# A change to a kernel

A Trainium2 kernel in Tile for eight cores. Each change is traced through the code before it is run; then its result is given, and at the end why.

## The inputs

From the reference program:

~~~python
D_MODEL = 1024
BATCH = 1
SEQ = 256
DEPTH = 2
GRID_W = 64
CTX_LEN = 256
HEAD_DIM = 64
NA_HEADS = 8
NA_WIDTH = NA_HEADS * HEAD_DIM
NA_WIN_ROWS = 8
NA_WIN_COLS = 16
NA_QBLOCK_COLS = 16
NA_KBLOCK_COLS = 2 * NA_WIN_COLS
LRU_WIDTH = D_MODEL // 2
LRU_BLOCKS = 8
LRU_BLOCK = LRU_WIDTH // LRU_BLOCKS
LRU_CONV_W = 4
LRU_C = 8.0
MIX_WIDTH = NA_WIDTH + LRU_WIDTH
MIX_IN_WIDTH = 3 * NA_WIDTH + 2 * LRU_WIDTH
FNET_GROUPS = 4
N_EXPERTS = 16
N_EXPERT_GROUPS = 4
EXPERTS_PER_GROUP = N_EXPERTS // N_EXPERT_GROUPS
TOP_K = 2
D_FF_EXPERT = 512
N_EVEN_LAYERS = (DEPTH + 1) // 2
N_ODD_LAYERS = DEPTH // 2
RMS_EPS = 1e-6
MASK_VALUE = -1e30
kernel_name = "hybrid_na_rglru_fnet_grouped_moe"
~~~

## The kernel

This version passes the check below. Parts that the changes do not touch are left out, as marked.

~~~python
import contextlib
import ml_dtypes
import numpy as np
import concourse.bass as bass
from concourse import mybir
BF = mybir.dt.bfloat16
ET = mybir.EngineType
I32 = mybir.dt.int32
CAP = -1
F32 = mybir.dt.float32
AF = mybir.ActivationFunctionType
ALU = mybir.AluOpType
AX = mybir.AxisListType
ALL = ("core_a", "core_b", "hbm")
GROUPS = [list(range(8))]
EPS = 1e-6
MASK = -1e30
def input_shard_spec():
    return {
        "c": (None, ALL),
        "c_ctx": (ALL,),
        "ada_w": (None, ALL, None),
# ... lines 23 to 35 left out
def _consts():
    n = np.arange(256)
    ang = 2.0 * np.pi * ((n[:, None] * n[None, :]) % 256) / 256.0
    dft = np.stack([np.cos(ang) / 16.0, np.sin(ang) / 16.0, -np.sin(ang) / 16.0])
    dft = dft.reshape(3, 2, 128, 256).transpose(2, 0, 1, 3).astype(ml_dtypes.bfloat16)
    ident = np.eye(128, dtype=np.float32)
# ... lines 42 to 45 left out
    m = np.tile(np.where(ok, 0.0, MASK), (2, 4))
# ... lines 47 to 49 left out
def kernel(tc, ins, outs):
# ... lines 51 to 55 left out
    V, S, G, T, Y = nc.vector, nc.scalar, nc.gpsimd, nc.tensor, nc.sync
    def exchange(pairs, **pat):
        with tc.collective(replica_groups=GROUPS, shared_outs=[d for d, _ in pairs], sems=len(pairs)) as cc:
            ns = [cc.remote_dma_broadcast_einops(d, s, remote_sem=r, **pat) for (d, s), r in zip(pairs, cc.sems)]
            for (d, _), r, n in zip(pairs, cc.sems, ns):
                cc.wait_inc(r, n, acquire=[d])
    with tc.sbuf_pool(name="sb", bufs=1) as sb, tc.psum_pool(name="ps", bufs=1) as ps, tc.manual_schedule():
        def tl(name, shape, dt=BF, **kw):
            return sb.tile(shape, dt, name=name, **kw)
        def pt(name, shape, tag, dt=F32, bufs=1):
            return ps.tile(shape, dt, name=name, tag=tag, bufs=bufs)
# ... lines 67 to 69 left out
        S.dma_start(out=cs_raw[:, 0:1], in_=ins["c"].rearrange("o p -> p o"))
        S.dma_start(out=cs_raw[:, 1:2], in_=ins["c_ctx"].rearrange("(p o) -> p o", o=1))
        S.preload_act_table_set("natural_log_exp_and_others")
        ada = [tl("ada0", [128, 6144], tag="ada")]
        Y.dma_start(out=ada[0][:, 0:2048], in_=ins["ada_w"][0, :, 0:2048])
        xin = tl("xin", [128, 4, 1024], tag="xin")
        win = tl("win", [128, 8, 5, 64], tag="win")
        wsrc = ins["mix_w_in"][0].rearrange("(k p) (c h e) -> p k c h e", p=128, c=5, h=8)
        def load_x(i, nm):
            Y.dma_start(out=xin[:, 2 * i:2 * i + 2, :], in_=ins[nm][0].rearrange("(t p) d -> p t d", p=128))
        def load_win(c):
            sc = (0, 1, 3, 2, 4)[c]
            Y.dma_start(out=win[:, :, c, :], in_=wsrc[:, :, sc, bass.ds(pid, 1), :])
# ... lines 83 to 90 left out
        ident, flip, maskt = cm[:, 0:128], cm[:, 128:256], cm[:, 256:512]
# ... lines 92 to 95 left out
        G.dma_start(out=ident, in_=cm_d[:, 0:128])
        G.dma_start(out=aux_r[0:96, :], in_=ins["ada_b"].rearrange("l (q p) -> (l q) p", p=128))
        G.dma_start(out=aux_r[96:112, :], in_=ins["norm_mix"].rearrange("l (q p) -> (l q) p", p=128))
        G.dma_start(out=aux_r[112:128, :], in_=ins["norm_ffn"].rearrange("l (q p) -> (l q) p", p=128))
        G.dma_start(out=lrow[0:4], in_=bass.AP(ins["lru_conv_w"], 0, [[64, 4], [0, 2], [1, 64]]))
        G.dma_start(out=lrow[4:5], in_=bass.AP(ins["lru_conv_b"], 0, [[0, 1], [0, 2], [1, 64]]))
        G.dma_start(out=lrow[5:6], in_=bass.AP(ins["lru_gate_r_b"], 0, [[0, 1], [64, 2], [1, 64]]))
        G.dma_start(out=lrow[6:7], in_=bass.AP(ins["lru_gate_i_b"], 0, [[0, 1], [64, 2], [1, 64]]))
# ... lines 104 to 123 left out
        xo_r = tl("xo_r", [32, 1024], tag="xo_r")
# ... lines 125 to 127 left out
        wg, wu, wd = [], [], []
# ... lines 129 to 133 left out
        dft = tl("dft", [128, 3, 2, 256])
        iota1 = tl("iota1", [128, 1], F32)
        iotar = tl("iotar", [128, 1], I32)
        def load_gu(l):
            for e in range(2):
                for w, nm in ((wg, "moe_w_gate"), (wu, "moe_w_up")):
                    for k in range(8):
                        Y.dma_start(out=w[l][:, e, k], in_=ins[nm][l, e, k * 128:(k + 1) * 128, :])
        def load_d(l):
            for e in range(2):
                for k in range(4):
                    for a in range(2):
                        Y.dma_start(out=wd[l][:, e, k, 512 * a:512 * a + 512], in_=ins["moe_w_down"][l, e, k * 128:(k + 1) * 128, 512 * a:512 * a + 512])
        def load_fnet():
            for k in range(4):
                Y.dma_start(out=fw[:, 2 * k:2 * k + 2], in_=ins["fnet_w_out"][0, k * 256:(k + 1) * 256, :].rearrange("(k p) c -> p k c", p=128))
            for d in range(3):
                Y.dma_start(out=dft[:, d], in_=dft_d[:, d, :, :])
        def after_pool(t):
            G.memset(t, 0.0)
        ones = tl("ones", [128, 128])
        V.memset(ones[:], 1.0)
        wsink = tl("wsink", [128, 512])
        V.memset(wsink[:], 0.0)
        def warm(n, tile, N=256):
            for _ in range(n):
                T.matmul(tile, ones[:], wsink[:, 0:N], start=True, stop=True)
# ... lines 161 to 193 left out
        G.memset(win[0:1, 0, 3, 0:1], 0.0)
        cc1.wait_inc(cc1.sems[0], n1, acquire=[mr1[:]])
        open1.__exit__(None, None, None)
        late_loads()
# ... lines 198 to 200 left out
        xT = tl("xT", [128, 2, 8, 256], tag="xT")
        junk = tl("junk", [128, 2, 1024], tag="pnj")
        def tr_x(i, h):
            tp = pt("tp", [128, 4, 256], "c", BF, 2)
            for k in range(4):
                for t in range(2):
                    T.transpose(tp[:, k, t * 128:(t + 1) * 128], xin[:, 2 * i + t, (4 * h + k) * 128:(4 * h + k + 1) * 128], ident)
            return tp
        def stats(i):
            s2 = slice(2 * i, 2 * i + 2)
            S.activation(msx[:, s2], ssx[:, s2], AF.Ln, scale=1.0 / 1024, bias=epsb[:, 0:1])
            S.activation(rsx[:, s2], msx[:, s2], AF.Exp, scale=-0.5)
# ... lines 213 to 233 left out
        wL = tl("wL", [128, 8, 5, 64], tag="wL")
        wC = tl("wC", [128, 8, 3, 64])
        wlo = tl("wlo", [128, 8, 3, 64], tag="wlo")
        def abc(s, n):
            return A0[:, :, s:s + 1].broadcast_to([128, 8, n])
        def flat(a):
            return a.rearrange("p c e -> p (c e)")
# ... lines 241 to 301 left out
        def ctx_hi(t):
            for k in range(8):
                T.matmul(qp[2 + t][:, 64:256], xT[:, 1, k, t * 128:(t + 1) * 128], flat(wC[:, k]), start=(k == 0), stop=False)
        def ctx_lo(t):
            for k in range(8):
                T.matmul(qp[2 + t][:, 64:128], xT[:, 1, k, t * 128:(t + 1) * 128], wlo[:, k, 2], start=False, stop=(k == 7))
# ... lines 308 to 320 left out
        def conv_in(s):
            xbT[s] = pt(f"xbT{s}", [128, 256], "ec"[s], bufs=1 + s)
            for u in range(2):
                x = qx[:, (1 - s) * 2 + u, 128:192]
                T.transpose(xbT[s][0:64, u * 128:u * 128 + 128], x, identf[:])
                T.transpose(xbT[s][64:128, 128 - u * 128:256 - u * 128], x, identf[:, ::-1])
# ... lines 327 to 331 left out
        md2 = tl("md2", [128, 10, 8], F32)
        Am = tl("Am", [128, 3, 8], F32)
        def ada_mm(l, q0, nq):
            m2 = pt("m2", [128, 48, 2], "a")
            for q in range(nq):
                T.matmul(m2[:, q, :], ada[l][:, (q0 + q) * 128:(q0 + q + 1) * 128], cs[:, 0:4:2], start=True, stop=True)
            return m2
        def ada_sum(mr, nq, r0):
            dst = md2[:, r0:r0 + nq // 8, :].rearrange("p a b -> p (a b)")
            V.tensor_reduce(dst, mr[:].rearrange("p r f -> p f r"), AX.X, ALU.add)
            V.tensor_tensor(dst, dst, aux[:, 16 + r0 * 8:16 + r0 * 8 + nq], ALU.add)
        def am(i, q, g0):
            V.scalar_tensor_tensor(Am[:, i, :], md2[:, q, :], 1.0, aux[:, g0:g0 + 8], ALU.add, ALU.mult)
# ... lines 345 to 352 left out
        S.activation(ssf, ssf, AF.Ln, scale=1.0 / 64, bias=epsb[:, 0:1])
        S.activation(rsf, ssf, AF.Exp, scale=-0.5)
# ... lines 355 to 369 left out
        def dup(i, lo):
            return qx[:, 2 * i:2 * i + 2, lo:lo + 64].unsqueeze(2).broadcast_to([128, 2, 2, 64])
        def rbc(i, a):
            return rs[:, 2 * i:2 * i + 2, a:a + 1].unsqueeze(3).broadcast_to([128, 2, 2, 64])
# ... lines 374 to 399 left out
        KH = tl("KH", [128, 512])
        KL = tl("KL", [64, 512])
        QS = tl("QS", [128, 256])
# ... lines 403 to 418 left out
        PT = tl("PT", [128, 4, 2, 128])
# ... lines 420 to 441 left out
        wz = pt("wz", [128, 512], "c", bufs=2)
# ... lines 443 to 460 left out
        for k in range(8):
            T.transpose(xop[:, k, :], xo_r[:, k * 128:(k + 1) * 128], ident[0:32, 0:32])
        xres = tl("xres", [128, 8, 32], F32)
        mixs = tl("mixs", [128, 256])
        op = pt("op", [64, 256], "e")
        for kk in range(4):
            T.matmul(op[:], vb[:, kk, :], PT[:, kk].rearrange("p t q -> p (t q)"), start=(kk == 0), stop=(kk == 3))
        wz = pt("wz", [128, 512], "a")
        warm(5, wz[:], 512)
        S.copy(mixs[0:64, :], op[:])
        S.copy(xres[:], xop[:])
        yy = tl("yy", [64, 256], F32)
        V.tensor_tensor(yy[:], hh[0:64, 256:512], hh[64:128, 511:255:-1], ALU.add)
        V.tensor_tensor(mixs[64:128, :], yy[:], gel[:], ALU.mult)
        Bm = (1, 4, 7)
        G.iota(iotar[:], pattern=[[0, 1]], base=1, channel_multiplier=1)
        G.tensor_copy(iota1[:], iotar[:])
        rwf = tl("rwf", [128, 8, 16], F32)
        G.tensor_copy(rwf[:], rw[:])
        sq = tl("sq", [128, 8, 32])
        pieces = ((0, 4), (4, 6), (6, 8))
        def part(t, a, b):
            return t[:, 256 * a:256 * b].rearrange("p (s m t) -> p s m t", s=8, t=32)
        def pair(t, mp):
            a, b = [p for p in pieces if p[0] <= 2 * mp < p[1]][0]
            return part(t, a, b)[:, :, 2 * mp - a:2 * mp - a + 2, :].rearrange("p s m t -> p m s t")
        def evict_blocks(produce, yb, tags="bb"):
            for mp in range(4):
                yp = pt("yp", [128, 2, 256], tags[mp % 2], bufs=2)
                for j in range(2):
                    produce(2 * mp + j, yp[:, j, :])
                (S.copy if mp % 2 else V.tensor_copy)(pair(yb, mp), yp[:].rearrange("p m (s t) -> p m s t", s=8))
        def new_yb():
            return tl("yb", [128, 2048], tag="wL")
        def reduce_update(yb, gate, fill=None, busy=True, add=None):
            yr = tl("yr", [128, 2048], tag="yr")
            exchange([tuple(part(t, a, b).rearrange("p s m t -> p s (m t)") for t in (yr, yb)) for a, b in pieces], rearrange="R p S f -> S p R f")
            if fill:
                fill()
            zsb = pt("zsb", [128, 512], "c", bufs=2)
            warm(6 if busy else 4, zsb[:], 512)
            for a, b in pieces:
                n = b - a
                zs = pt("zs", [128, n, 32], "c", bufs=2)
                src = part(yr, a, b).rearrange("p s m t -> p s (m t)")
                for r in range(8):
                    T.matmul(zs[:].rearrange("p m t -> p (m t)"), ident, src[:, r], start=(r == 0), stop=(r == 7))
                tz = tl("tz", [128, n, 32], F32, tag="tz", bufs=2)
                V.tensor_tensor(tz[:], zs[:], gate[:, a:b].unsqueeze(2).broadcast_to([128, n, 32]), ALU.mult)
                if add:
                    add(a, b, tz[:], xres[:, a:b, :])
                else:
                    V.tensor_tensor(xres[:, a:b, :], tz[:], xres[:, a:b, :], ALU.add)
        def norm(l_i, warmups=6, split=True):
            xa = tl("xa", [128, 8, 32], F32, tag="xa")
            for a, c in pieces if split else ((0, 8),):
                b = slice(a, c)
                S.activation(sq[:, b, :], xres[:, b, :], AF.Square)
                V.tensor_tensor(xa[:, b], xres[:, b], Am[:, l_i, b].unsqueeze(2).broadcast_to([128, c - a, 32]), ALU.mult)
            sp_ = pt("sp_", [128, 256], "a")
            warm(warmups, sp_[:])
            for k in range(8):
                T.matmul(sp_[:, 0:32], ones[:], sq[:, k, :], start=(k == 0), stop=(k == 7))
            rt = tl("rt", [128, 32], F32, tag="rt")
            S.activation(rt[:], sp_[:, 0:32], AF.Ln, scale=1.0 / 1024, bias=epsb[:, 0:1])
            S.activation(rt[:], rt[:], AF.Exp, scale=-0.5)
            return xa, rt
        def finish_h(l_i, xa, rt, E=V):
            hl = tl("hl", [128, 2, 128], tag="hl", bufs=2)
            bm = md2[:, Bm[l_i], :].unsqueeze(2).broadcast_to([128, 8, 32])
            hx = tl("hx", [128, 8, 32], F32, tag="hx")
            for h in range(2):
                b = slice(4 * h, 4 * h + 4)
                E.tensor_tensor(hx[:, b], xa[:, b], rt[:].unsqueeze(1).broadcast_to([128, 4, 32]), ALU.mult)
                E.tensor_tensor(hl[:, h].rearrange("p (t k) -> p k t", k=4), hx[:, b], bm[:, b], ALU.add)
            return hl
        def send(cc, i, d, s, **pat):
            n = cc.remote_dma_broadcast_einops(d, s, remote_sem=cc.sems[i], **pat)
            cc.wait_inc(cc.sems[i], n, acquire=[d])
        def view(hall):
            return lambda k, t: hall[:, k // 4, slice(0, 8) if t is None else slice(4 * t, 4 * t + 4)].rearrange("p r (t k) -> p (r t) k", k=4)[:, :, k % 4]
        def router_bias_term(l_i):
            bmx = tl("bmx", [128, 8, 32], F32, tag="hx")
            G.tensor_copy(bmx[:], md2[:, Bm[l_i], :].unsqueeze(2).broadcast_to([128, 8, 32]))
            lp = pt("lpb", [32, 16], "a")
            for k in range(8):
                T.matmul(lp[:], bmx[:, k, :], rwf[:, k, :], start=(k == 0), stop=(k == 7))
            lb = tl("lb", [32, 16], F32, tag="lb")
            S.copy(lb[:], lp[:])
            return lb
        def rt_(name, shape, dt=F32):
            return tl("r_" + name, shape, dt, tag="r_" + name)
        def moe(l, fills=None, add=None):
            l_i = 2 * l
            xa, rt = norm(l_i, split=(l == 0))
            lp = pt("lp", [32, 16], "e")
            for k in range(8):
                T.matmul(lp[:], xa[:, k, :], rwf[:, k, :], start=(k == 0), stop=(k == 7))
            rj = rt_("j", [32, 32])
            rc = rt_("c", [32, 1])
            V.scalar_tensor_tensor(rj[:], rt[0:32, :], 1.0, identf[0:32, 0:32], ALU.mult, ALU.mult, accum_out=rc[:, 0:1])
            s_ = rt_("s", [32, 16])
            V.scalar_tensor_tensor(s_[:], lp[:], rc[:, 0:1], lbs[l][:], ALU.mult, ALU.add)
            S.activation(s_[:], s_[:], AF.Exp, scale=-1.0)
            hl = finish_h(l_i, xa, rt, G)
            S.preload_act_table(AF.Silu)
            if fills:
                fills[0]()
            else:
                wz = pt("wz", [128, 512], "c", bufs=2)
                warm(8, wz[:], 512)
            hall = tl("hall", [128, 2, 8, 128], tag="xT")
            gr = tl("gr", [32, 8, 2], tag="gr", bufs=2)
            mr = tl("mr", [32, 8, 1], F32, tag="mr", bufs=2)
            with tc.collective(replica_groups=GROUPS, shared_outs=[hall[:, 0], hall[:, 1], mr[:], gr[:]], sems=4) as cc:
                for h in range(2):
                    send(cc, h, hall[:, h], hl[:, h], repeat="R p f -> S p R f")
                V.tensor_scalar(s_[:], s_[:], 1.0, None, ALU.add)
                V.reciprocal(s_[:], s_[:])
                sel = rt_("sel", [32, 16])
                V.tensor_tensor(sel[:], s_[:], rb[:], ALU.add)
                s5 = sel[:].rearrange("p (q c) -> p q c", c=2)
                hi = rt_("hi", [32, 8])
                su = rt_("su", [32, 8])
                V.tensor_reduce(hi[:], s5, AX.X, ALU.max)
                V.tensor_reduce(su[:], s5, AX.X, ALU.add)
                hp = rt_("hp", [32, 4])
                sx = rt_("sx", [32, 4])
                V.tensor_reduce(hp[:], hi[:].rearrange("p (g c) -> p g c", c=2), AX.X, ALU.add)
                V.tensor_reduce(sx[:], su[:].rearrange("p (g c) -> p g c", c=2), AX.X, ALU.max)
                gs = rt_("gs", [32, 4])
                V.tensor_tensor(gs[:], hp[:], sx[:], ALU.max)
                gm = rt_("gm", [32, 1])
                V.tensor_reduce(gm[:], gs[:], AX.X, ALU.max)
                mk = rt_("mk", [32, 4])
                V.tensor_scalar(mk[:], gs[:], gm[:, 0:1], 1.0, ALU.is_ge, ALU.subtract)
                msel = rt_("msel", [32, 16])
                V.scalar_tensor_tensor(
                    msel[:].rearrange("p (g c) -> p g c", c=4), mk[:].unsqueeze(2).broadcast_to([32, 4, 4]), 1e30,
                    sel[:].rearrange("p (g c) -> p g c", c=4), ALU.mult, ALU.add)
                top = rt_("top", [32, 8])
                V.max(top[:], msel[:])
                h2 = rt_("h2", [32, 8])
                V.tensor_reduce(h2[:], msel[:].rearrange("p (q c) -> p q c", c=2), AX.X, ALU.max)
                m8 = rt_("m8", [32, 8, 1])
                V.tensor_scalar(m8[:, :, 0], h2[:], top[:, 1:2], None, ALU.is_ge)
                send(cc, 2, mr[:], m8[:], rearrange="R p S f -> S p R f")
                gt = rt_("gt", [32, 16])
                den = rt_("den", [32, 1])
                V.scalar_tensor_tensor(gt[:], msel[:], top[:, 1:2], s_[:], ALU.is_ge, ALU.mult, accum_out=den[:, 0:1])
                V.reciprocal(den[:], den[:])
                gb_ = rt_("gb", [32, 8, 2], BF)
                V.tensor_scalar(gb_[:].rearrange("p s e -> p (s e)"), gt[:], den[:, 0:1], None, ALU.mult)
                send(cc, 3, gr[:], gb_[:], rearrange="R p S f -> S p R f")
                after_pool(wd[l][0:1, 0, 0, 0:1])
                load_d(l)
                if l == 0:
                    load_gu(1)
            hk = view(hall)
            mb = tl("mb", [128, 4, 1024], tag="xin")
            htok = mb[:, 0:2]
            idb = ident[0:32, 0:32].unsqueeze(1).broadcast_to([32, 8, 32])
            exm = rt_("exm", [32, 8, 32], BF)
            V.tensor_tensor(exm[:], mr[:].broadcast_to([32, 8, 32]), idb, ALU.mult)
            tps = []
            for t in range(2):
                tp = pt("htp", [128, 8, 128], "c", BF, 2)
                for k in range(8):
                    T.transpose(tp[:, k, :], hk(k, t), ident)
                tps.append(tp)
            S.copy(htok[:, 1].rearrange("p (k d) -> p k d", k=8), tps[1][:])
            row = pt("row", [128, 256], "e")
            warm(2, row[:])
            T.matmul(row[:], ones[0:32, :], exm[:].rearrange("p r t -> p (r t)"), start=True, stop=True)
            if fills:
                fills[1]()
                exchange([(mrb[:], msb[:, 1])], repeat="R p f -> S p R f")
                fills[2]()
            else:
                wz = pt("wz", [128, 512], "c", bufs=2)
                warm(5, wz[:], 512)
            exg = rt_("exg", [32, 2, 8, 32], BF)
            for e in range(2):
                G.tensor_tensor(exg[:, e], gr[:, :, e].unsqueeze(2).broadcast_to([32, 8, 32]), idb, ALU.mult)
            cum = tl("cum", [128, 256], F32, tag="th0")
            V.tensor_tensor_scan(cum[:], onesf[:, 0:1].broadcast_to([128, 256]), row[:], 0.0, ALU.mult, ALU.add)
            cnt = tl("cnt", [1, 1], I32, tag="cnt", bufs=2)
            S.copy(cnt[:], cum[0:1, 255:256])
            slot = tl("slot", [128, 256], tag="slot")
            V.scalar_tensor_tensor(slot[:], cum[:], iota1[:, 0:1], row[:], ALU.is_equal, ALU.mult)
            V.tensor_copy(htok[:, 0].rearrange("p (k d) -> p k d", k=8), tps[0][:])
            stp = pt("stp", [128, 2, 128], "b", BF, 2)
            for t in range(2):
                T.transpose(stp[:, t, :], slot[:, 128 * t:128 * t + 128], ident)
            wz = pt("wz", [128, 512], "d", bufs=2)
            warm(2, wz[:], 512)
            tok = tl("tok", [128, 2, 128], tag="tok")
            S.copy(tok[:], stp[:])
            rv = nc.values_load(cnt[0:1, 0:1], engines=[ET.PE, ET.Activation, ET.DVE, ET.Pool, ET.SP],
                                skip_runtime_bounds_check_because="only compared, never used as an address")
            yb = new_yb()
            with tc.If(rv < CAP + 1) as cmp:
                sparse(l, mb, slot, tok, exg, yb)
            with cmp.Else():
                dense(l, hk, exg, yb, mb[:, 0:2])
            S.preload_act_table_set("natural_log_exp_and_others")
            if l == 0:
                wd.append(tl("wd1", [128, 2, 4, 1024], tag="wg0"))
            reduce_update(yb, md2[:, (3, 9)[l], :], None if l else fill0, add=add)
        def gate_rows(exg):
            grow = pt("grow", [128, 2, 256], "a")
            T.matmul(grow[:].rearrange("p e t -> p (e t)"), ones[0:32, :], exg[:].rearrange("p e r t -> p (e r t)"), start=True, stop=True)
            return grow
        def sparse(l, mb, slot, tok, exg, yb):
            htok = mb[:, 0:2]
            xg = mb[:, 2].rearrange("p (k s) -> p k s", k=8)
            for j in range(4):
                xp = pt("xgp", [128, 2, 128], "db"[j // 2], bufs=2)
                for k in range(2):
                    for t in range(2):
                        T.matmul(xp[:, k, :], htok[:, t, (2 * j + k) * 128:(2 * j + k + 1) * 128], tok[:, t, :], start=(t == 0), stop=(t == 1))
                if j % 2:
                    S.copy(xg[:, 2 * j:2 * j + 2, :], xp[:])
                else:
                    V.tensor_copy(xg[:, 2 * j:2 * j + 2, :], xp[:])
            act = tl("act_s", [128, 8, 128], tag="PT")
            aus = []
            gsl = rt_("gsl", [128, 2])
            gj = tl("gj", [128, 256], F32, tag="cum2")
            gd = tl("gd", [128, 2, 128], tag="gd")
            gw = None
            def gated(i):
                V.tensor_tensor(act[:, 2 * i:2 * i + 2, :], aus[i][:], gw[:, i // 2, :].unsqueeze(1).broadcast_to([128, 2, 128]), ALU.mult)
            for i in range(4):
                e, f0 = i // 2, 2 * (i % 2)
                gu = pt("gus", [128, 2, 2, 128], "c", bufs=2)
                for f in range(2):
                    for j, w in enumerate((wg[l], wu[l])):
                        for k in range(8):
                            T.matmul(gu[:, f, j, :], w[:, e, k, (f0 + f) * 128:(f0 + f + 1) * 128], xg[:, k, :], start=(k == 0), stop=(k == 7))
                sl = tl("sls", [128, 2, 128], F32, tag="sl", bufs=2)
                S.activation(sl[:], gu[:, :, 0, :], AF.Silu)
                au = tl(f"aus{i}", [128, 2, 128], F32, tag="aus", bufs=2)
                V.tensor_tensor(au[:], gu[:, :, 1, :], sl[:], ALU.mult)
                aus.append(au)
                if i == 0:
                    grow = gate_rows(exg)
                    for x in range(2):
                        V.scalar_tensor_tensor(gj[:], slot[:], 1.0, grow[:, x, :], ALU.mult, ALU.mult, accum_out=gsl[:, x:x + 1])
                    V.tensor_tensor(gd[:], ident.unsqueeze(1).broadcast_to([128, 2, 128]), gsl[:].unsqueeze(2).broadcast_to([128, 2, 128]), ALU.mult)
                elif i == 1:
                    gw = pt("gw", [128, 2, 128], "e")
                    T.matmul(gw[:].rearrange("p e s -> p (e s)"), ones[:], gd[:].rearrange("p e s -> p (e s)"), start=True, stop=True)
                    gated(0)
                    gated(1)
                else:
                    gated(i)
            ys = mb[:, 3]
            yq = [pt(f"ysp{q}", [128, 256], "dc"[q // 2], bufs=2) for q in range(4)]
            def down(q, e):
                for i in range(4 * e, 4 * e + 4):
                    T.matmul(yq[q][:], act[:, i, :], wd[l][:, e, i % 4, 256 * q:256 * q + 256], start=(i == 0), stop=(i == 7))
            def take(q):
                (S.copy if q % 2 else V.tensor_copy)(ys[:, 256 * q:256 * q + 256], yq[q][:])
            def scatter(q):
                yp = pt("yp", [128, 2, 256], "b", bufs=2)
                for j in range(2):
                    T.matmul(yp[:, j, :], ys[:, 256 * q + 128 * j:256 * q + 128 * j + 128], slot[:], start=True, stop=True)
                (V.tensor_copy if q in (1, 2) else S.copy)(pair(yb, q), yp[:].rearrange("p m (s t) -> p m s t", s=8))
            for q in range(4):
                down(q, 0)
            down(0, 1)
            take(0)
            down(1, 1)
            take(1)
            scatter(0)
            down(2, 1)
            take(2)
            scatter(1)
            down(3, 1)
            take(3)
            scatter(2)
            scatter(3)
        def dense(l, hk, exg, yb, tmp):
            gsr = tl("gsr", [128, 2, 256], tag="cum2")
            S.copy(gsr[:], gate_rows(exg)[:])
            act = tl("act", [128, 2, 4, 256], tag="qx")
            with tc.For_i(0, 2) as e:
                with tc.For_i(0, 4) as f:
                    gu = pt("gu", [128, 2, 256], "d", bufs=2)
                    for i, w in enumerate((wg[l], wu[l])):
                        for k in range(8):
                            wk = w[:, bass.ds(e, 1), k, bass.ds(f * 128, 128)].rearrange("p o f -> p (o f)")
                            T.matmul(gu[:, i, :], wk, hk(k, None), start=(k == 0), stop=(k == 7))
                    sl = tl("sl", [128, 256], F32, tag="sl", bufs=2)
                    S.activation(sl[:], gu[:, 0, :], AF.Silu)
                    au = tl("au", [128, 256], F32, tag="aus", bufs=2)
                    V.tensor_tensor(au[:], gu[:, 1, :], sl[:], ALU.mult)
                    ge = gsr[:, bass.ds(e, 1), :].rearrange("p o t -> p (o t)")
                    V.tensor_tensor(act[:, bass.ds(e, 1), bass.ds(f, 1), :].rearrange("p a o t -> p (a o t)"), au[:], ge, ALU.mult)
            tmp = tmp.rearrange("p a d -> p (a d)").rearrange("p (m t) -> p m t", t=256)
            with tc.For_i(0, 8) as m:
                yp = pt("ypd", [128, 256], "b", bufs=2)
                for i in range(8):
                    T.matmul(yp[:], wd[l][:, i // 4, i % 4, bass.ds(m * 128, 128)], act[:, i // 4, i % 4, :], start=(i == 0), stop=(i == 7))
                V.tensor_copy(tmp[:, bass.ds(m, 1), :].rearrange("p o t -> p (o t)"), yp[:])
            for q in range(4):
                V.tensor_copy(pair(yb, q), tmp[:, 2 * q:2 * q + 2, :].rearrange("p m (s t) -> p m s t", s=8))
        MM = tl("MM", [128, 8, 2, 128], tag="win")
        gf = tl("gf", [128, 1], F32)
        def spectrum(k0, k1):
            for k in range(k0, k1):
                g, at = k // 2, k % 2
                mp = pt("mp", [128, 2, 128], "d", bufs=2)
                for ci in range(2):
                    for bt in range(2):
                        T.matmul(mp[:, ci, :], dft[:, ci, bt, at * 128:at * 128 + 128], fw[:, g * 2 + bt, :], start=(bt == 0), stop=(bt == 1))
                S.copy(MM[:, k], mp[:])
        def fill0():
            ada_sum(mrb, 48, 4)
            am(1, 5, 104)
            am(2, 8, 120)
            V.tensor_copy(gf[:], md2[:, 6, bass.ds(pidv, 1)])
        S.preload_act_table_set("natural_log_exp_and_others")
        lbs = [router_bias_term(0)]
        yb = new_yb()
        evict_blocks(lambda m, o: T.matmul(o, wo[:, m * 128:(m + 1) * 128], mixs[:], start=True, stop=True), yb, "bd")
        reduce_update(yb, md2[:, 0, :], busy=False, fill=lambda: (after_pool(fw[0:1, 0, 0:1]), load_fnet()))
        mrb = None
        def fill_a():
            nonlocal m2b
            m2b = ada_mm(1, 0, 48)
            S.copy(msb[:, 0], m2b[:, 0:48, 0])
            wz = pt("wz", [128, 512], "c", bufs=2)
            warm(3, wz[:], 512)
            spectrum(0, 4)
        def fill_b():
            V.tensor_tensor(msb[:, 1], m2b[:, 0:48, 1], msb[:, 0], ALU.add)
            spectrum(4, 6)
        def fill_c():
            spectrum(6, 8)
        m2b = None
        msb = tl("msb", [128, 2, 48], F32)
        mrb = tl("mrb", [128, 8, 48], F32)
        moe(0, (fill_a, fill_b, fill_c))
        hl = finish_h(1, *norm(1))
        hall = tl("hall", [128, 2, 8, 128], tag="xT")
        exchange([(hall[:, h], hl[:, h]) for h in range(2)], repeat="R p f -> S p R f")
        wz = pt("wz", [128, 512], "c", bufs=2)
        warm(7, wz[:], 512)
        lbs.append(router_bias_term(2))
        hk = view(hall)
        U = tl("U", [128, 2, 256])
        for t in range(2):
            up = pt("up", [128, 256], "b", bufs=2)
            if t == 0:
                warm(4, up[:])
            for k in range(8):
                T.matmul(up[:], hk(k, t), MM[:, k].rearrange("p c n -> p (c n)"), start=(k == 0), stop=(k == 7))
            if t:
                S.copy(U[:, t, :], up[:])
            else:
                V.tensor_copy(U[:, t, :], up[:])
        fo = pt("fo", [128, 256], "e")
        n = 0
        for t in range(2):
            for ci, di in ((0, 0), (1, 2)):
                T.matmul(fo[:], U[:, t, ci * 128:(ci + 1) * 128], dft[:, di, t, :], start=(n == 0), stop=(n == 3))
                n += 1
        fs = tl("fs", [128, 8, 32], F32)
        V.tensor_scalar(fs[:].rearrange("p s t -> p (s t)"), fo[:], gf[:, 0:1], None, ALU.mult)
        fr = tl("fr", [128, 8, 32], F32)
        wz = pt("wz", [128, 512], "c", bufs=2)
        warm(5, wz[:], 512)
        exchange([(fr[:], fs[:])], rearrange="R p S f -> S p R f")
        V.tensor_tensor(xres[:], fr[:], xres[:], ALU.add)
        xo = tl("xo", [128, 8, 32])
        def add_out(a, b, z, x):
            V.tensor_tensor(xo[:, a:b], z, x, ALU.add)
        moe(1, add=add_out)
        xot = tl("xot", [32, 1024], tag="xo_r")
        for i, (a, b) in enumerate(pieces):
            tpo = pt("tpo", [32, (b - a) * 128], "eab"[i], BF, (1, 1, 2)[i])
            for k in range(a, b):
                T.transpose(tpo[:, (k - a) * 128:(k - a + 1) * 128], xo[:, k, :], ident)
            (V.tensor_copy if i == 1 else S.copy)(xot[:, 128 * a:128 * b], tpo[:])
        xall = tl("xall", [128, 8192], tag="wu0")
        alls = [xall[0:32, 1024 * a:1024 * b].rearrange("p (r d) -> p r d", r=8) for a, b in pieces]
        exchange([(d, xot[:, 128 * a:128 * b]) for d, (a, b) in zip(alls, pieces)], repeat="R p f -> S p R f")
        for i, (a, b) in enumerate(pieces):
            (S if i % 2 else Y).dma_start(out=out[0, :, 128 * a:128 * b].rearrange("(r p) d -> p r d", p=32), in_=alls[i])
~~~

## The check

Each version is built for the chip and then run in the instruction-level simulator with its race detector on. The run must end, and the outputs must be finite and agree with the reference within bounds. A version can fail by a data race, a semaphore race, a deadlock, NaN or inf, wrong values, a read of memory that it has not written, or a refusal by the build. The simulator fills memory that was never written with NaN and refuses most reads of bytes that still belong to an earlier tile. Tile gives a tile its slot at its first write; tiles of one tag take their slots in the order in which the code first writes them, while other ready work may be reordered; a deadlock over slots is found when the kernel is built. The race detector takes semaphore waits and drains, with what follows from them, as order. Queue order serves between TensorE's matmuls and transposes, except in the row-tile case below; on another engine it does not order a compute instruction's write after an earlier compute instruction's read, whatever the distance. It also counts as data races, when nothing orders them, two engines on one PSUM bank and 32-partition quadrant, reads included; two matmuls from different row tiles of one tiling mode into one bank and quadrant; and two Pool instructions in which different Q7 cores both read or both write the same 16 partitions, the cores being counted from each operand's start partition. A wait on an engine's compute instruction covers its earlier compute instructions. Most reads of SBUF or PSUM bytes last written under another tensor's name are refused, padding included.

## Change 1, to the kernel above

~~~diff
--- before.py
+++ after.py
@@ -6,7 +6,8 @@
 BF = mybir.dt.bfloat16
 ET = mybir.EngineType
 I32 = mybir.dt.int32
-CAP = -1
+FAST = 64
+CAP = 128
 F32 = mybir.dt.float32
 AF = mybir.ActivationFunctionType
 ALU = mybir.AluOpType
@@ -475,6 +476,12 @@
         Bm = (1, 4, 7)
         G.iota(iotar[:], pattern=[[0, 1]], base=1, channel_multiplier=1)
         G.tensor_copy(iota1[:], iotar[:])
+        iota64 = tl("iota64", [128, 1], F32)
+        G.tensor_copy(iota64[0:64], iota1[0:64])
+        G.tensor_scalar(iota64[64:128], iota1[64:128], -64.0, None, ALU.add)
+        caps = tl("caps", [1, 2], F32)
+        G.memset(caps[:, 0:1], -float(FAST))
+        G.memset(caps[:, 1:2], -float(CAP))
         rwf = tl("rwf", [128, 8, 16], F32)
         G.tensor_copy(rwf[:], rw[:])
         sq = tl("sq", [128, 8, 32])
@@ -550,7 +557,7 @@
             return lb
         def rt_(name, shape, dt=F32):
             return tl("r_" + name, shape, dt, tag="r_" + name)
-        def moe(l, fills=None, add=None):
+        def moe(l, fills=None, add=None, then=None):
             l_i = 2 * l
             xa, rt = norm(l_i, split=(l == 0))
             lp = pt("lp", [32, 16], "e")
@@ -571,8 +578,9 @@
                 warm(8, wz[:], 512)
             hall = tl("hall", [128, 2, 8, 128], tag="xT")
             gr = tl("gr", [32, 8, 2], tag="gr", bufs=2)
-            mr = tl("mr", [32, 8, 1], F32, tag="mr", bufs=2)
-            with tc.collective(replica_groups=GROUPS, shared_outs=[hall[:, 0], hall[:, 1], mr[:], gr[:]], sems=4) as cc:
+            mr = tl("mr", [32, 8, 2], tag="mr", bufs=2)
+            ma = tl("ma", [32, 8, 24], tag="ma", bufs=2)
+            with tc.collective(replica_groups=GROUPS, shared_outs=[hall[:, 0], hall[:, 1], mr[:], ma[:], gr[:]], sems=5) as cc:
                 for h in range(2):
                     send(cc, h, hall[:, h], hl[:, h], repeat="R p f -> S p R f")
                 V.tensor_scalar(s_[:], s_[:], 1.0, None, ALU.add)
@@ -600,18 +608,18 @@
                     sel[:].rearrange("p (g c) -> p g c", c=4), ALU.mult, ALU.add)
                 top = rt_("top", [32, 8])
                 V.max(top[:], msel[:])
-                h2 = rt_("h2", [32, 8])
-                V.tensor_reduce(h2[:], msel[:].rearrange("p (q c) -> p q c", c=2), AX.X, ALU.max)
-                m8 = rt_("m8", [32, 8, 1])
-                V.tensor_scalar(m8[:, :, 0], h2[:], top[:, 1:2], None, ALU.is_ge)
-                send(cc, 2, mr[:], m8[:], rearrange="R p S f -> S p R f")
+                mk24 = rt_("mk24", [32, 24], BF)
+                V.tensor_scalar(mk24[:, 0:16], msel[:], top[:, 1:2], None, ALU.is_ge)
+                send(cc, 2, mr[:], mk24[:, 0:16].rearrange("p (s e) -> p s e", e=2), rearrange="R p S f -> S p R f")
+                V.tensor_reduce(mk24[:, 16:24], mk24[:, 0:16].rearrange("p (s e) -> p s e", e=2), AX.X, ALU.max)
+                send(cc, 3, ma[:], mk24[:], repeat="R p f -> S p R f")
                 gt = rt_("gt", [32, 16])
                 den = rt_("den", [32, 1])
                 V.scalar_tensor_tensor(gt[:], msel[:], top[:, 1:2], s_[:], ALU.is_ge, ALU.mult, accum_out=den[:, 0:1])
                 V.reciprocal(den[:], den[:])
                 gb_ = rt_("gb", [32, 8, 2], BF)
                 V.tensor_scalar(gb_[:].rearrange("p s e -> p (s e)"), gt[:], den[:, 0:1], None, ALU.mult)
-                send(cc, 3, gr[:], gb_[:], rearrange="R p S f -> S p R f")
+                send(cc, 4, gr[:], gb_[:], rearrange="R p S f -> S p R f")
                 after_pool(wd[l][0:1, 0, 0, 0:1])
                 load_d(l)
                 if l == 0:
@@ -619,9 +627,6 @@
             hk = view(hall)
             mb = tl("mb", [128, 4, 1024], tag="xin")
             htok = mb[:, 0:2]
-            idb = ident[0:32, 0:32].unsqueeze(1).broadcast_to([32, 8, 32])
-            exm = rt_("exm", [32, 8, 32], BF)
-            V.tensor_tensor(exm[:], mr[:].broadcast_to([32, 8, 32]), idb, ALU.mult)
             tps = []
             for t in range(2):
                 tp = pt("htp", [128, 8, 128], "c", BF, 2)
@@ -631,58 +636,81 @@
             S.copy(htok[:, 1].rearrange("p (k d) -> p k d", k=8), tps[1][:])
             row = pt("row", [128, 256], "e")
             warm(2, row[:])
-            T.matmul(row[:], ones[0:32, :], exm[:].rearrange("p r t -> p (r t)"), start=True, stop=True)
+            by_expert(row, mr)
+            cntp = pt("cntp", [1, 24], "a")
+            for r in range(8):
+                T.matmul(cntp[:], ones[0:32, 0:1], ma[:, r, :], start=(r == 0), stop=(r == 7))
+            over = tl("over", [1, 2], F32, tag="over", bufs=2)
+            oj = rt_("oj", [1, 24])
+            S.activation(oj[:, 0:16], cntp[:, 0:16], AF.Relu, bias=caps[:, 0:1], accum_out=over[:, 0:1])
+            S.activation(oj[:, 16:24], cntp[:, 16:24], AF.Relu, bias=caps[:, 1:2], accum_out=over[:, 1:2])
             if fills:
                 fills[1]()
                 exchange([(mrb[:], msb[:, 1])], repeat="R p f -> S p R f")
                 fills[2]()
             else:
                 wz = pt("wz", [128, 512], "c", bufs=2)
-                warm(5, wz[:], 512)
-            exg = rt_("exg", [32, 2, 8, 32], BF)
+                warm(2, wz[:], 512)
+            cum, slot = slots(row, iota64)
+            V.tensor_copy(htok[:, 0].rearrange("p (k d) -> p k d", k=8), tps[0][:])
+            tok = slots_to_tokens(slot)
+            engines = [ET.PE, ET.Activation, ET.DVE, ET.Pool, ET.SP]
+            why = "only compared, never used as an address"
+            rv = nc.values_load(over[0:1, 0:1].bitcast(I32), engines=engines, skip_runtime_bounds_check_because=why)
+            def finish():
+                S.preload_act_table_set("natural_log_exp_and_others")
+                if l == 0:
+                    wd[1:] = [tl("wd1", [128, 2, 4, 1024], tag="wg0")]
+                reduce_update(yb, md2[:, (3, 9)[l], :], None if l else fill0, add=add)
+                then()
+            yb = new_yb()
+            with tc.If(rv < 1) as cmp:
+                few(l, mb, slot, tok, gr, yb)
+                finish()
+            with cmp.Else():
+                rv2 = nc.values_load(over[0:1, 1:2].bitcast(I32), engines=engines, skip_runtime_bounds_check_because=why)
+                idb = ident[0:32, 0:32].unsqueeze(1).broadcast_to([32, 8, 32])
+                exg = rt_("exg", [32, 2, 8, 32], BF)
+                for e in range(2):
+                    G.tensor_tensor(exg[:, e], gr[:, :, e].unsqueeze(2).broadcast_to([32, 8, 32]), idb, ALU.mult)
+                mu = rt_("mu", [32, 8], BF)
+                V.tensor_reduce(mu[:], mr[:], AX.X, ALU.max)
+                exm = rt_("exm", [32, 8, 32], BF)
+                V.tensor_tensor(exm[:], mu[:].unsqueeze(2).broadcast_to([32, 8, 32]), idb, ALU.mult)
+                row = pt("row", [128, 256], "e")
+                T.matmul(row[:], ones[0:32, :], exm[:].rearrange("p r t -> p (r t)"), start=True, stop=True)
+                cum, slot = slots(row, iota1)
+                tok = slots_to_tokens(slot)
+                with tc.If(rv2 < 1) as cmp2:
+                    sparse(l, mb, slot, tok, exg, yb)
+                with cmp2.Else():
+                    dense(l, hk, exg, yb, mb[:, 0:2])
+                finish()
+        def by_expert(out_, src):
             for e in range(2):
-                G.tensor_tensor(exg[:, e], gr[:, :, e].unsqueeze(2).broadcast_to([32, 8, 32]), idb, ALU.mult)
+                for r in range(8):
+                    T.matmul(out_[64 * e:64 * e + 64, 32 * r:32 * r + 32], src[:, r, e:e + 1].broadcast_to([32, 64]), ident[0:32, 0:32], start=True, stop=True)
+        def slots(row, index):
             cum = tl("cum", [128, 256], F32, tag="th0")
             V.tensor_tensor_scan(cum[:], onesf[:, 0:1].broadcast_to([128, 256]), row[:], 0.0, ALU.mult, ALU.add)
-            cnt = tl("cnt", [1, 1], I32, tag="cnt", bufs=2)
-            S.copy(cnt[:], cum[0:1, 255:256])
-            slot = tl("slot", [128, 256], tag="slot")
-            V.scalar_tensor_tensor(slot[:], cum[:], iota1[:, 0:1], row[:], ALU.is_equal, ALU.mult)
-            V.tensor_copy(htok[:, 0].rearrange("p (k d) -> p k d", k=8), tps[0][:])
+            slot = tl("slot", [128, 256], tag="slot", bufs=2)
+            V.scalar_tensor_tensor(slot[:], cum[:], index[:, 0:1], row[:], ALU.is_equal, ALU.mult)
+            return cum, slot
+        def slots_to_tokens(slot):
             stp = pt("stp", [128, 2, 128], "b", BF, 2)
             for t in range(2):
                 T.transpose(stp[:, t, :], slot[:, 128 * t:128 * t + 128], ident)
             wz = pt("wz", [128, 512], "d", bufs=2)
             warm(2, wz[:], 512)
-            tok = tl("tok", [128, 2, 128], tag="tok")
+            tok = tl("tok", [128, 2, 128], tag="tok", bufs=2)
             S.copy(tok[:], stp[:])
-            rv = nc.values_load(cnt[0:1, 0:1], engines=[ET.PE, ET.Activation, ET.DVE, ET.Pool, ET.SP],
-                                skip_runtime_bounds_check_because="only compared, never used as an address")
-            yb = new_yb()
-            with tc.If(rv < CAP + 1) as cmp:
-                sparse(l, mb, slot, tok, exg, yb)
-            with cmp.Else():
-                dense(l, hk, exg, yb, mb[:, 0:2])
-            S.preload_act_table_set("natural_log_exp_and_others")
-            if l == 0:
-                wd.append(tl("wd1", [128, 2, 4, 1024], tag="wg0"))
-            reduce_update(yb, md2[:, (3, 9)[l], :], None if l else fill0, add=add)
+            return tok
         def gate_rows(exg):
             grow = pt("grow", [128, 2, 256], "a")
             T.matmul(grow[:].rearrange("p e t -> p (e t)"), ones[0:32, :], exg[:].rearrange("p e r t -> p (e r t)"), start=True, stop=True)
             return grow
         def sparse(l, mb, slot, tok, exg, yb):
-            htok = mb[:, 0:2]
-            xg = mb[:, 2].rearrange("p (k s) -> p k s", k=8)
-            for j in range(4):
-                xp = pt("xgp", [128, 2, 128], "db"[j // 2], bufs=2)
-                for k in range(2):
-                    for t in range(2):
-                        T.matmul(xp[:, k, :], htok[:, t, (2 * j + k) * 128:(2 * j + k + 1) * 128], tok[:, t, :], start=(t == 0), stop=(t == 1))
-                if j % 2:
-                    S.copy(xg[:, 2 * j:2 * j + 2, :], xp[:])
-                else:
-                    V.tensor_copy(xg[:, 2 * j:2 * j + 2, :], xp[:])
+            xg = gather(mb, tok)
             act = tl("act_s", [128, 8, 128], tag="PT")
             aus = []
             gsl = rt_("gsl", [128, 2])
@@ -715,32 +743,67 @@
                     gated(1)
                 else:
                     gated(i)
+            down_scatter(l, mb, lambda q, e, yq: [
+                T.matmul(yq[:], act[:, i, :], wd[l][:, e, i % 4, 256 * q:256 * q + 256], start=(i == 0), stop=(i == 7))
+                for i in range(4 * e, 4 * e + 4)], slot, yb)
+        def down_scatter(l, mb, produce, weights, yb):
             ys = mb[:, 3]
             yq = [pt(f"ysp{q}", [128, 256], "dc"[q // 2], bufs=2) for q in range(4)]
-            def down(q, e):
-                for i in range(4 * e, 4 * e + 4):
-                    T.matmul(yq[q][:], act[:, i, :], wd[l][:, e, i % 4, 256 * q:256 * q + 256], start=(i == 0), stop=(i == 7))
             def take(q):
                 (S.copy if q % 2 else V.tensor_copy)(ys[:, 256 * q:256 * q + 256], yq[q][:])
             def scatter(q):
                 yp = pt("yp", [128, 2, 256], "b", bufs=2)
                 for j in range(2):
-                    T.matmul(yp[:, j, :], ys[:, 256 * q + 128 * j:256 * q + 128 * j + 128], slot[:], start=True, stop=True)
+                    T.matmul(yp[:, j, :], ys[:, 256 * q + 128 * j:256 * q + 128 * j + 128], weights[:], start=True, stop=True)
                 (V.tensor_copy if q in (1, 2) else S.copy)(pair(yb, q), yp[:].rearrange("p m (s t) -> p m s t", s=8))
             for q in range(4):
-                down(q, 0)
-            down(0, 1)
+                produce(q, 0, yq[q])
+            produce(0, 1, yq[0])
             take(0)
-            down(1, 1)
+            produce(1, 1, yq[1])
             take(1)
             scatter(0)
-            down(2, 1)
+            produce(2, 1, yq[2])
             take(2)
             scatter(1)
-            down(3, 1)
+            produce(3, 1, yq[3])
             take(3)
             scatter(2)
             scatter(3)
+        def gather(mb, tok):
+            htok = mb[:, 0:2]
+            xg = mb[:, 2].rearrange("p (k s) -> p k s", k=8)
+            for j in range(4):
+                xp = pt("xgp", [128, 2, 128], "db"[j // 2], bufs=2)
+                for k in range(2):
+                    for t in range(2):
+                        T.matmul(xp[:, k, :], htok[:, t, (2 * j + k) * 128:(2 * j + k + 1) * 128], tok[:, t, :], start=(t == 0), stop=(t == 1))
+                if j % 2:
+                    S.copy(xg[:, 2 * j:2 * j + 2, :], xp[:])
+                else:
+                    V.tensor_copy(xg[:, 2 * j:2 * j + 2, :], xp[:])
+            return xg
+        def few(l, mb, slot, tok, gr, yb):
+            xg = gather(mb, tok)
+            act = tl("act_f", [128, 2, 4, 64], tag="PT")
+            slotg = tl("slotg", [128, 256], tag="slotg")
+            for i in range(4):
+                e, f0 = i // 2, 2 * (i % 2)
+                gu = pt("gus", [128, 2, 2, 64], "c", bufs=2)
+                for f in range(2):
+                    for j, w in enumerate((wg[l], wu[l])):
+                        for k in range(8):
+                            T.matmul(gu[:, f, j, :], w[:, e, k, (f0 + f) * 128:(f0 + f + 1) * 128], xg[:, k, 64 * e:64 * e + 64], start=(k == 0), stop=(k == 7))
+                sl = tl("sls", [128, 2, 64], F32, tag="sl", bufs=2)
+                S.activation(sl[:], gu[:, :, 0, :], AF.Silu)
+                V.tensor_tensor(act[:, e, f0:f0 + 2, :], gu[:, :, 1, :], sl[:], ALU.mult)
+                if i == 0:
+                    grow = pt("grow", [128, 256], "a")
+                    by_expert(grow, gr)
+                    V.tensor_tensor(slotg[:], slot[:], grow[:], ALU.mult)
+            down_scatter(l, mb, lambda q, e, yq: [
+                T.matmul(yq[64 * e:64 * e + 64, :], act[:, e, f, :], wd[l][:, e, f, 256 * q:256 * q + 256], start=(f == 0), stop=(f == 3))
+                for f in range(4)], slotg, yb)
         def dense(l, hk, exg, yb, tmp):
             gsr = tl("gsr", [128, 2, 256], tag="cum2")
             S.copy(gsr[:], gate_rows(exg)[:])
@@ -782,7 +845,7 @@
             am(2, 8, 120)
             V.tensor_copy(gf[:], md2[:, 6, bass.ds(pidv, 1)])
         S.preload_act_table_set("natural_log_exp_and_others")
-        lbs = [router_bias_term(0)]
+        lbs = {0: router_bias_term(0)}
         yb = new_yb()
         evict_blocks(lambda m, o: T.matmul(o, wo[:, m * 128:(m + 1) * 128], mixs[:], start=True, stop=True), yb, "bd")
         reduce_update(yb, md2[:, 0, :], busy=False, fill=lambda: (after_pool(fw[0:1, 0, 0:1]), load_fnet()))
@@ -802,50 +865,52 @@
         m2b = None
         msb = tl("msb", [128, 2, 48], F32)
         mrb = tl("mrb", [128, 8, 48], F32)
-        moe(0, (fill_a, fill_b, fill_c))
-        hl = finish_h(1, *norm(1))
-        hall = tl("hall", [128, 2, 8, 128], tag="xT")
-        exchange([(hall[:, h], hl[:, h]) for h in range(2)], repeat="R p f -> S p R f")
-        wz = pt("wz", [128, 512], "c", bufs=2)
-        warm(7, wz[:], 512)
-        lbs.append(router_bias_term(2))
-        hk = view(hall)
-        U = tl("U", [128, 2, 256])
-        for t in range(2):
-            up = pt("up", [128, 256], "b", bufs=2)
-            if t == 0:
-                warm(4, up[:])
-            for k in range(8):
-                T.matmul(up[:], hk(k, t), MM[:, k].rearrange("p c n -> p (c n)"), start=(k == 0), stop=(k == 7))
-            if t:
-                S.copy(U[:, t, :], up[:])
-            else:
-                V.tensor_copy(U[:, t, :], up[:])
-        fo = pt("fo", [128, 256], "e")
-        n = 0
-        for t in range(2):
-            for ci, di in ((0, 0), (1, 2)):
-                T.matmul(fo[:], U[:, t, ci * 128:(ci + 1) * 128], dft[:, di, t, :], start=(n == 0), stop=(n == 3))
-                n += 1
-        fs = tl("fs", [128, 8, 32], F32)
-        V.tensor_scalar(fs[:].rearrange("p s t -> p (s t)"), fo[:], gf[:, 0:1], None, ALU.mult)
-        fr = tl("fr", [128, 8, 32], F32)
-        wz = pt("wz", [128, 512], "c", bufs=2)
-        warm(5, wz[:], 512)
-        exchange([(fr[:], fs[:])], rearrange="R p S f -> S p R f")
-        V.tensor_tensor(xres[:], fr[:], xres[:], ALU.add)
-        xo = tl("xo", [128, 8, 32])
-        def add_out(a, b, z, x):
-            V.tensor_tensor(xo[:, a:b], z, x, ALU.add)
-        moe(1, add=add_out)
-        xot = tl("xot", [32, 1024], tag="xo_r")
-        for i, (a, b) in enumerate(pieces):
-            tpo = pt("tpo", [32, (b - a) * 128], "eab"[i], BF, (1, 1, 2)[i])
-            for k in range(a, b):
-                T.transpose(tpo[:, (k - a) * 128:(k - a + 1) * 128], xo[:, k, :], ident)
-            (V.tensor_copy if i == 1 else S.copy)(xot[:, 128 * a:128 * b], tpo[:])
-        xall = tl("xall", [128, 8192], tag="wu0")
-        alls = [xall[0:32, 1024 * a:1024 * b].rearrange("p (r d) -> p r d", r=8) for a, b in pieces]
-        exchange([(d, xot[:, 128 * a:128 * b]) for d, (a, b) in zip(alls, pieces)], repeat="R p f -> S p R f")
-        for i, (a, b) in enumerate(pieces):
-            (S if i % 2 else Y).dma_start(out=out[0, :, 128 * a:128 * b].rearrange("(r p) d -> p r d", p=32), in_=alls[i])
+        def rest():
+            hl = finish_h(1, *norm(1))
+            hall = tl("hall", [128, 2, 8, 128], tag="xT")
+            exchange([(hall[:, h], hl[:, h]) for h in range(2)], repeat="R p f -> S p R f")
+            wz = pt("wz", [128, 512], "c", bufs=2)
+            warm(7, wz[:], 512)
+            lbs[1] = router_bias_term(2)
+            hk = view(hall)
+            U = tl("U", [128, 2, 256])
+            for t in range(2):
+                up = pt("up", [128, 256], "b", bufs=2)
+                if t == 0:
+                    warm(4, up[:])
+                for k in range(8):
+                    T.matmul(up[:], hk(k, t), MM[:, k].rearrange("p c n -> p (c n)"), start=(k == 0), stop=(k == 7))
+                if t:
+                    S.copy(U[:, t, :], up[:])
+                else:
+                    V.tensor_copy(U[:, t, :], up[:])
+            fo = pt("fo", [128, 256], "e")
+            n = 0
+            for t in range(2):
+                for ci, di in ((0, 0), (1, 2)):
+                    T.matmul(fo[:], U[:, t, ci * 128:(ci + 1) * 128], dft[:, di, t, :], start=(n == 0), stop=(n == 3))
+                    n += 1
+            fs = tl("fs", [128, 8, 32], F32)
+            V.tensor_scalar(fs[:].rearrange("p s t -> p (s t)"), fo[:], gf[:, 0:1], None, ALU.mult)
+            fr = tl("fr", [128, 8, 32], F32)
+            wz = pt("wz", [128, 512], "c", bufs=2)
+            warm(5, wz[:], 512)
+            exchange([(fr[:], fs[:])], rearrange="R p S f -> S p R f")
+            V.tensor_tensor(xres[:], fr[:], xres[:], ALU.add)
+            xo = tl("xo", [128, 8, 32])
+            xot = tl("xot", [32, 1024], tag="xo_r")
+            def add_out(a, b, z, x):
+                V.tensor_tensor(xo[:, a:b], z, x, ALU.add)
+            def turn():
+                for i, (a, b) in enumerate(pieces):
+                    tpo = pt("tpo", [32, (b - a) * 128], "eab"[i], BF, (1, 1, 2)[i])
+                    for k in range(a, b):
+                        T.transpose(tpo[:, (k - a) * 128:(k - a + 1) * 128], xo[:, k, :], ident)
+                    (V.tensor_copy if i == 1 else S.copy)(xot[:, 128 * a:128 * b], tpo[:])
+            moe(1, add=add_out, then=turn)
+            xall = tl("xall", [128, 8192], tag="wu0")
+            alls = [xall[0:32, 1024 * a:1024 * b].rearrange("p (r d) -> p r d", r=8) for a, b in pieces]
+            exchange([(d, xot[:, 128 * a:128 * b]) for d, (a, b) in zip(alls, pieces)], repeat="R p f -> S p R f")
+            for i, (a, b) in enumerate(pieces):
+                Y.dma_start(out=out[0, :, 128 * a:128 * b].rearrange("(r p) d -> p r d", p=32), in_=alls[i])
+        moe(0, (fill_a, fill_b, fill_c), then=rest)
~~~

### Trace

1. The diff, hunk by hunk.
 - Constants: `CAP` goes from -1 to 128, with a new `FAST = 64`. The If can now take its first branch.
 - Setup: new SBUF tiles `iota64` and `caps`, and four Pool instructions between `G.tensor_copy(iota1[:], iotar[:])` and `G.tensor_copy(rwf[:], rw[:])`.
 - `moe`: new argument `then`; `mr` becomes bf16 `[32, 8, 2]`; new `ma` `[32, 8, 24]`; the collective has 5 semaphores.
 - Routing: `mk24` replaces `h2` and `m8`; sends go to indices 2, 3 and 4.
 - Counting: `by_expert(row, mr)`; `cntp` in PSUM tag "a"; two Relu activations into `over`.
 - Branches: `few`, or nested `sparse`/`dense`. `finish()` with its collective runs inside each branch. `slot` and `tok` get 2 buffers.
 - `down_scatter`, `gather` and `few` are split out. `lbs` becomes a dict, and `rest`/`turn` move the tail into the branches.

2. Setup arithmetic. `iota1` holds p+1, from base 1 and multiplier 1. `iota64[0:64]` copies 1..64. `iota64[64:128]` is 65-64=1 up to 128-64=64. All 128 rows are written before `slots(row, iota64)`. `caps` holds -64 and -128 on partition 0, the only partition `cntp` uses. Each name has its writer.

3. Does every pair of the added Pool instructions, and their neighbours, have an order? Cores are counted from each operand's start partition. In Pool order:
 - P1 `G.tensor_copy(iota1[:], iotar[:])`: start 0, core k on 16k..16k+15, so core 4 has 64-79.
 - P2 `G.tensor_copy(iota64[0:64], iota1[0:64])`: start 0, cores 0-3 on 0-63.
 - P3 `G.tensor_scalar(iota64[64:128], iota1[64:128], ...)`: start 64 for both operands, so core 0 has 64-79 and core 3 has 112-127.
 - P4, P5 memsets of `caps`: partition 0, core 0.
 - P6 `G.tensor_copy(rwf[:], rw[:])`: start 0, core 4 reads and writes 64-79 and core 7 has 112-127.

 P1 against P3: core 4 and core 0 share partitions 64-79, but P3 reads `iota1`, which P1 wrote. That true dependency is what Tile's tracking turns into a wait, so the pair is ordered.

 P2 against P3: 0-63 against 64-127, disjoint. P4 and P5 keep to core 0 on partition 0, as do P2 and P6 there.

 P3 against P6: core 0 of P3 and core 4 of P6 both write 64-79 (`iota64`, `rwf`) and both read 64-79 (`iota1`, `rw`). The same holds for cores 1/5, 2/6 and 3/7.

4. What could order P3 before P6? P6 touches only `rwf` and `rw`. `rwf` is a fresh tile with its own name as tag, and P3 writes `iota64`, so there is no data or slot dependency. A wait on the load of `rw` concerns work issued before P3. P4 and P5 depend on nothing in P3. The first consumer of `iota64` is `slots(row, iota64)` on VectorE, far after P6.

 Does queue order serve? The Trainium skill's GPSIMD page says consecutive Pool instructions are no barrier: each core starts its share of the next one when its own share is done. Core 4 has no work in P2 to P5 and can start P6 while core 0 is still in P3. The check counts both-read and both-write on the same 16 partitions, whatever the bytes. The pair P3/P6 is thus a conflict on every run unless Tile adds a wait, since the code sits on the straight path.

5. Could reordering remove it? The kernel is under `tc.manual_schedule()`, and no printed dependency separates the two in either direction. Swapping them leaves the same pair.

6. `by_expert(row, mr)`. lhsT is `src[:, r, e:e+1].broadcast_to([32, 64])` and rhs is `ident[0:32, 0:32]`, both bf16 with K=32 on partitions 0-31. For r=0, e=0 it writes rows 0-63, columns 0-31; r=7, e=1 writes rows 64-127, columns 224-255. Each output is one matmul with `start=True`, and none accumulates, so clearing bits of the bank costs nothing. The row tile stays at 0.

7. `cntp` in tag "a", one buffer. In `moe(0)` `fill_a` leaves `m2b` there, and `fill_b` reads it after `cntp` is written in the code. Is that a cycle? `cntp`'s first matmul waits for `V.tensor_tensor(msb[:, 1], m2b[:, 0:48, 1], ...)`. That instruction needs `m2b` and `msb[:, 0]`, both produced in `fill_a`. Nothing in front of it on VectorE needs `cntp`, whose readers are on ScalarE. It is ready work that can go ahead, so no cycle appears in the printed lines.

8. `over`. Relu(count-64) summed is 0.0 or positive. As int32 bits this is 0, or at least 0x3f800000 for integer counts, so `rv < 1` means that no expert exceeds 64. Relu is in every table set, so the earlier Silu preload does not harm it. `ma` is sent with `repeat` to all cores and `cntp` adds all eight blocks, so all cores choose the same branch and the collectives inside it match up.

9. `mk24`. Columns 0:16 are sent, then 16:24 are written from them by a max, then the whole tile is sent. The later write is disjoint from the bytes under the first send. A max into bf16 of 0/1 values is exact. Semaphore indices 0..4 fit `sems=5`.

10. `few`. `yq[64 * e:64 * e + 64, :]` is M=64; `start` at f=0 clears quadrants 0-1 for e=0 and quadrants 2-3 for e=1, so the halves do not disturb each other. `gus` is 2·2·64·4 = 1024 bytes, within one bank, and each eight-step group ends before the next starts. `slotg` takes one PSUM input (`grow`) and one SBUF input. Values agree: row 64e+s of `slot` marks the token of expert e at slot s, and `slotg` puts its gate on it.

11. The tail. `rest` is traced once per outer branch, and `wd[1:] = [...]` and `lbs[1] = ...` replace rather than append, so index 1 stays valid. `xot` is written by `turn` in both inner branches before the final exchange. How the builder carries slots across branches is not visible in the printed lines, so nothing is rested on it.

12. Weighing. The routing, counting and `few` path trace to correct values, and the slot wait of step 7 resolves. The one definite fault is P3 against P6, with different Q7 cores on partitions 64-127 and no printed wait between. It lies before either `moe` call and does not depend on data. The remaining doubt is whether the builder adds an unseen Pool wait. The forecast is a data race reported on the Pool instructions around `iota64[64:128]` and `rwf`.

Verdict before the run: it fails with a data race (chance of passing: 12 in 100).

### Result

The version deadlocked.

~~~text
concourse.bass_interp.DeadlockException: Deadlock detected!
Tile hall_1474 (needed by I-1475, InstRemoteDMABroadcastHostgenTriggerAnt from kernel.py::59) is waiting for a slot of tag 'xT' of pool 'sb' (bufs=1); all of that tag's slots are held by hall_941.
If the tiles on a line above must be live at the same time, raise bufs= for their tag or give some of them another tag.
Core 0, ins I-1476, InstRegisterAlu from kernel.py::59 deadlocked waiting for instruction I-1475, InstRemoteDMABroadcastHostgenTriggerAnt from kernel.py::59 to start in instruction I-1476
Core 0, ins I-1477, InstRemoteDMABroadcastHostgenTriggerAnt from kernel.py::60 deadlocked waiting for instruction I-1475, InstRemoteDMABroadcastHostgenTriggerAnt from kernel.py::59 to complete in instruction I-1477
Core 0, ins I-1477, InstRemoteDMABroadcastHostgenTriggerAnt from kernel.py::60 deadlocked waiting for instruction I-1476, InstRegisterAlu from kernel.py::59 to start in instruction I-1477
Core 0, ins I-1478, InstRemoteDMABroadcastHostgenTriggerAnt from kernel.py::60 deadlocked waiting for instruction I-1477, InstRemoteDMABroadcastHostgenTriggerAnt from kernel.py::60 to start in instruction I-1478
Core 0, ins I-1479, InstRemoteWaitInc from kernel.py::62 deadlocked waiting for instruction I-1477, InstRemoteDMABroadcastHostgenTriggerAnt from kernel.py::60 to complete in instruction I-1479
Core 0, ins I-1479, InstRemoteWaitInc from kernel.py::62 deadlocked waiting for instruction I-1475, InstRemoteDMABroadcastHostgenTriggerAnt from kernel.py::59 to start in instruction I-1479
Core 0, ins I-1479, InstRemoteWaitInc from kernel.py::62 deadlocked waiting for instruction I-1478, InstRemoteDMABroadcastHostgenTriggerAnt from kernel.py::60 to start in instruction I-1479
Core 0, ins I-1480, InstRemoteWaitInc from kernel.py::62 de
~~~

## Trying a fix

The message, cut in its last line, says that `hall_1474` waits for the only slot of tag 'xT', held by `hall_941`. Traffic from `kernel.py::59` and `::60`, then `::62`, queues behind I-1475: an `exchange`, so `hall_1474` is the hall of `rest`, and `hall_941` that of `moe(0)`. The change's `finish()` calls `then()`, that is `rest`, inside the first arm, while the `Else` arm, later in the code, still reads `hall_941` through `dense(l, hk, ...)`. Its release waits for that reader, behind `rest`. `mb` ('xin'), `yb` ('wL'), `wd1` ('wg0') and `xall` ('wu0') likely meet the same circle. A repair has to start `rest` after both arms. Second buffers would leave 16 KiB successors for two weight tags. Only layer 0's `rest` moves; both reductions and `turn` stay in the arms. Step 4's separate Pool pair is removed by using VectorE.

~~~diff
--- before.py
+++ after.py
@@ -479,5 +479,5 @@
         iota64 = tl("iota64", [128, 1], F32)
         G.tensor_copy(iota64[0:64], iota1[0:64])
-        G.tensor_scalar(iota64[64:128], iota1[64:128], -64.0, None, ALU.add)
+        V.tensor_scalar(iota64[64:128], iota1[64:128], -64.0, None, ALU.add)
         caps = tl("caps", [1, 2], F32)
         G.memset(caps[:, 0:1], -float(FAST))
@@ -660,8 +660,7 @@
             def finish():
                 S.preload_act_table_set("natural_log_exp_and_others")
-                if l == 0:
-                    wd[1:] = [tl("wd1", [128, 2, 4, 1024], tag="wg0")]
                 reduce_update(yb, md2[:, (3, 9)[l], :], None if l else fill0, add=add)
-                then()
+                if then:
+                    then()
             yb = new_yb()
             with tc.If(rv < 1) as cmp:
@@ -914,3 +913,5 @@
             for i, (a, b) in enumerate(pieces):
                 Y.dma_start(out=out[0, :, 128 * a:128 * b].rearrange("(r p) d -> p r d", p=32), in_=alls[i])
-        moe(0, (fill_a, fill_b, fill_c), then=rest)
+        moe(0, (fill_a, fill_b, fill_c))
+        wd.append(tl("wd1", [128, 2, 4, 1024], tag="wg0"))
+        rest()
~~~

After the join no arm needs layer 0's hall, `mb`, `yb` or gate and up weights, so all five successors can take their slots. Inside the arms the reduction asks only for `yr`, `tz` and PSUM tiles that no later arm holds; `turn` likewise. No SBUF is added. The risks are collectives inside arms, the order of PSUM accesses in `few` and `by_expert`, and some further fault that the deadlock hid. These keep the forecast moderate. Chance of passing: 62 in 100.

The patched version was refused by the build.

~~~text
(Matmult: I-487)Source Kernel "test_kernel:timed_kernel"File "kernel.py",line 327 [INTERNAL_ERROR] [NCC_IBIR151] PSUM partition on transpose matrix multiplication outputs must be 0, got partition 64 instead! - Please open a support ticket at https:/issues/new. You may also be able to obtain more information using the 'XLA_IR_DEBUG' and 'XLA_HLO_DEBUG' environment variables.
~~~

### A second try, on top of the first

The slot deadlock is not reported any more; the run now stops at a build refusal. NCC_IBIR151 names `Matmult: I-487`, line 327: a transpose matmul whose PSUM output starts at partition 64 instead of 0. Line 326 of the first listing, shifted one by the new `FAST` line, is in `conv_in`: `T.transpose(xbT[s][64:128, ...], x, identf[:, ::-1])`. The change did not write it, and the first listing passed with it, so what made the build test it here cannot be recounted from printed lines. A repair can produce the same values without transpose mode. `x.T` times the flipped identity is an ordinary fp32 matmul: K=128, 64 output rows, one product by 1.0 per element, `start` and `stop` set. No other printed transpose writes from partition 64; `by_expert` already uses plain matmuls.

~~~diff
--- before.py
+++ after.py
@@ -325,5 +325,5 @@
                 x = qx[:, (1 - s) * 2 + u, 128:192]
                 T.transpose(xbT[s][0:64, u * 128:u * 128 + 128], x, identf[:])
-                T.transpose(xbT[s][64:128, 128 - u * 128:256 - u * 128], x, identf[:, ::-1])
+                T.matmul(xbT[s][64:128, 128 - u * 128:256 - u * 128], x, identf[:, ::-1], start=True, stop=True)
         conv_in(1)
         gbp = pt("gbp", [64, 256], "c", bufs=2)
~~~

The named instruction loses its transpose mode and keeps operands and place; the outputs do not accumulate, so cleared bits cost nothing, and no slot is added. A plain matmul into partitions 64-127 is the form that `few` also uses. The chief risks are a like transpose in left-out lines, a refusal of something else that this one hid, and the simulator, perhaps not yet reached, with collectives inside the arms. Chance of passing: 50 in 100.

The patched version passed the check.

The run confirms that starting `rest` after the join ends the slot cycle, and that the plain matmul ends the refusal; the patched version was not run on a chip. It cures the fault, giving up layer 0's tail inside the arms. That a repair has to start `rest` after both arms is too strong: the message also offers more buffers or other tags, though the printed lines do not show whether SBUF has room for them. That the reduction asks "only" for `yr`, `tz` and PSUM tiles is false: `gf` in layer 0 and `xo` in layer 1 are first written there, under tags of their own. `turn` "likewise" is false too: `xot` takes 'xo_r' there. No later arm holds an earlier tile of these tags, so the repair stands. The VectorE hunk is not proven, nor is the Pool pair.

## Why change 1 failed

A slot is released only after every accessor of its tile, readers in a later arm included, and an arm is scheduled as a unit. A one-buffer successor inside the first arm therefore waits for a reader that cannot come before that arm ends, whatever `rv` is. Before the change the successors were first written after the join, when `sparse` and `dense` were already placed.

The second fault has its own rule, which the build's message gives: this fp32 transpose matmul must put its PSUM output at partition 0. An ordinary matmul with the same operands gives the same product, and the build takes it at partition 64. The first listing passed with that transpose, and the printed lines do not show why.

On a chip. The build stops while the instructions are being ordered, so no program exists and nothing reaches a chip.

The trace in hindsight. Step 11 went wrong. It saw that `rest` is traced inside the branches, then set slots aside as "not visible in the printed lines". The tags were printed: `hall` of `moe(0)` and `hall` of `rest` share `tag="xT"` in a pool with `bufs=1`, and `dense` reads the first through `hk` in the later arm. Listing the last reader of each one-buffer tile against its next first write would have shown the cycle, on 'wL' and 'xin' as well. Step 7 tested this kind of slot wait, but only for `cntp`. Step 12 was therefore wrong to call the Pool pair the one definite fault.

Steps 3 to 5 forecast a race between two Pool instructions. No printed run tests it: the first stopped at the deadlock, and both tries had moved the `iota64[64:128]` line to VectorE. Even a real race would have come second, since a slot deadlock stops the build. No step of the trace looked at `conv_in`, which the change leaves alone.

To carry over. When a change moves a tile's first write into an If arm and every slot of its tag is already taken, look for accesses to the tiles that hold them in a later arm or after the join: a slot whose tile is still accessed there cannot be released before the first arm ends.
